# MLA decode scores over the cached latents computed from split hi/lo operands

A Trainium2 kernel in raw Bass, reviewed for correctness before it was run.

## The reference

~~~python
import math
import jax
import jax.numpy as jnp
from jax import lax
import numpy as np
D_MODEL = 2048
BATCH = 1
SEQ = 256
DEPTH = 1
DEC_BATCH = 1
DEC_SEQ = 64
PAST_LEN = 512
CHUNK = 64
Q_BLOCK = 128
EPS = 1e-6
NEG_INF = -1e30
D_FF = 5632
DA_HEADS = 8
DA_HALF = 64
DA_HEAD_DIM = 2 * DA_HALF
DA_WIDTH = DA_HEADS * DA_HEAD_DIM
MLA_HEADS = 8
Q_LORA = 512
KV_LORA = 256
QK_NOPE = 128
QK_ROPE = 64
QK_HEAD = QK_NOPE + QK_ROPE
V_HEAD = 128
MLA_WIDTH = MLA_HEADS * V_HEAD
MIX_WIDTH = DA_WIDTH + MLA_WIDTH
IN_COLS = 3 * DA_WIDTH + Q_LORA + KV_LORA + QK_ROPE
ROPE_THETA = 10000.0
kernel_name = "hymba_diffattn_mla_macaron_stream"
def _rmsnorm(x, g):
    xf = x.astype(jnp.float32)
    y = xf * lax.rsqrt(jnp.mean(xf * xf, axis=-1, keepdims=True) + EPS)
    return (y * g.astype(jnp.float32)).astype(x.dtype)
def _swiglu(x, w_gate, w_up, w_down):
    return (jax.nn.silu(x @ w_gate) * (x @ w_up)) @ w_down
def _alibi_slopes(n):
    return jnp.asarray(np.array([2.0 ** (-8.0 * (i + 1) / n) for i in range(n)], np.float32))
def _rope(x, pos):
    half = x.shape[-1] // 2
    inv = ROPE_THETA ** (-jnp.arange(half, dtype=jnp.float32) / half)
    ang = pos.astype(jnp.float32)[:, None] * inv[None, :]
    cos = jnp.cos(ang)[:, None, :]
    sin = jnp.sin(ang)[:, None, :]
    xf = x.astype(jnp.float32)
    x1, x2 = xf[..., :half], xf[..., half:]
    return jnp.concatenate([x1 * cos - x2 * sin, x1 * sin + x2 * cos], axis=-1).astype(x.dtype)
def _chunk_mask(qpos, kpos):
    return (kpos[None, :] // CHUNK) <= (qpos[:, None] // CHUNK)
def _diff_attn_core(q, qpos, k, v, kpos, lam, slopes):
    mask = _chunk_mask(qpos, kpos)
    dist = jnp.abs(qpos[:, None] - kpos[None, :]).astype(jnp.float32)
    bias = -slopes[:, None, None] * dist[None]
    scale = DA_HALF ** -0.5
    def probs(qa, ka):
        s = jnp.einsum("bqhd,bkhd->bhqk", qa, ka, preferred_element_type=jnp.float32) * scale + bias
        return jax.nn.softmax(jnp.where(mask, s, NEG_INF), axis=-1)
    a = probs(q[..., :DA_HALF], k[..., :DA_HALF]) - lam * probs(q[..., DA_HALF:], k[..., DA_HALF:])
    return jnp.einsum("bhqk,bkhd->bqhd", a.astype(v.dtype), v)
def _mla_core(q, qpos, k, v, kpos):
    mask = _chunk_mask(qpos, kpos)
    s = jnp.einsum("bqhd,bkhd->bhqk", q, k, preferred_element_type=jnp.float32) * (QK_HEAD ** -0.5)
    p = jax.nn.softmax(jnp.where(mask, s, NEG_INF), axis=-1)
    return jnp.einsum("bhqk,bkhd->bqhd", p.astype(v.dtype), v)
def _attend(fn, q, qpos, blocked):
    if not blocked:
        return fn(q, qpos)
    B, T = q.shape[0], q.shape[1]
    nb = T // Q_BLOCK
    qb = jnp.moveaxis(q.reshape((B, nb, Q_BLOCK) + q.shape[2:]), 1, 0)
    pb = qpos.reshape(nb, Q_BLOCK)
    out = lax.map(lambda a: fn(a[0], a[1]), (qb, pb))
    return jnp.moveaxis(out, 0, 1).reshape((B, T) + out.shape[3:])
def _token_mix(h, qpos, past, w_in, lq1, lk1, lq2, lk2, da_subln, q_norm, w_uq,
               kv_norm, w_ukv, w_out, layer_idx, blocked):
    B, T, _ = h.shape
    z = h @ w_in
    o1, o2, o3 = DA_WIDTH, 2 * DA_WIDTH, 3 * DA_WIDTH
    o4, o5 = o3 + Q_LORA, o3 + Q_LORA + KV_LORA
    da_q = z[..., :o1].reshape(B, T, DA_HEADS, DA_HEAD_DIM)
    da_k = z[..., o1:o2].reshape(B, T, DA_HEADS, DA_HEAD_DIM)
    da_v = z[..., o2:o3].reshape(B, T, DA_HEADS, DA_HEAD_DIM)
    c_q = z[..., o3:o4]
    c_kv = _rmsnorm(z[..., o4:o5], kv_norm)
    k_r = _rope(z[..., o5:][:, :, None, :], qpos)[:, :, 0, :]
    q_m = (_rmsnorm(c_q, q_norm) @ w_uq).reshape(B, T, MLA_HEADS, QK_HEAD)
    q_m = jnp.concatenate([q_m[..., :QK_NOPE], _rope(q_m[..., QK_NOPE:], qpos)], axis=-1)
    if past is None:
        k_all, v_all, ckv_all, kr_all = da_k, da_v, c_kv, k_r
        kpos = qpos
    else:
        ck, cv, cckv, ckr = past
        k_all = jnp.concatenate([ck, da_k], axis=1)
        v_all = jnp.concatenate([cv, da_v], axis=1)
        ckv_all = jnp.concatenate([cckv, c_kv], axis=1)
        kr_all = jnp.concatenate([ckr, k_r], axis=1)
        kpos = jnp.arange(ck.shape[1] + T, dtype=jnp.int32)
    Tk = k_all.shape[1]
    lam_init = 0.8 - 0.6 * math.exp(-0.3 * layer_idx)
    lam = (jnp.exp(jnp.sum(lq1.astype(jnp.float32) * lk1.astype(jnp.float32)))
           - jnp.exp(jnp.sum(lq2.astype(jnp.float32) * lk2.astype(jnp.float32))) + lam_init)
    slopes = _alibi_slopes(DA_HEADS)
    out_da = _attend(lambda qb, pb: _diff_attn_core(qb, pb, k_all, v_all, kpos, lam, slopes),
                     da_q, qpos, blocked)
    out_da = _rmsnorm(out_da, da_subln) * (1.0 - lam_init)
    kv = (ckv_all @ w_ukv).reshape(B, Tk, MLA_HEADS, QK_NOPE + V_HEAD)
    k_m = jnp.concatenate(
        [kv[..., :QK_NOPE], jnp.broadcast_to(kr_all[:, :, None, :], (B, Tk, MLA_HEADS, QK_ROPE))], axis=-1)
    v_m = kv[..., QK_NOPE:]
    out_mla = _attend(lambda qb, pb: _mla_core(qb, pb, k_m, v_m, kpos), q_m, qpos, blocked)
    merged = jnp.concatenate([out_da.reshape(B, T, DA_WIDTH), out_mla.reshape(B, T, MLA_WIDTH)], axis=-1)
    return merged @ w_out, (da_k, da_v, c_kv, k_r)
def _trunk(x, qpos, caches, w, blocked):
    (ffn1_norm, ffn1_w_gate, ffn1_w_up, ffn1_w_down, mix_norm, w_in,
     lq1, lk1, lq2, lk2, da_subln, q_norm, w_uq, kv_norm, w_ukv, w_out,
     ffn2_norm, ffn2_w_gate, ffn2_w_up, ffn2_w_down, final_norm) = w
    states = []
    for l in range(DEPTH):
        x = x + 0.5 * _swiglu(_rmsnorm(x, ffn1_norm[l]), ffn1_w_gate[l], ffn1_w_up[l], ffn1_w_down[l])
        past = None if caches is None else (caches[0][l], caches[1][l], caches[2][l], caches[3][l])
        y, st = _token_mix(_rmsnorm(x, mix_norm[l]), qpos, past, w_in[l], lq1[l], lk1[l], lq2[l], lk2[l],
                           da_subln[l], q_norm[l], w_uq[l], kv_norm[l], w_ukv[l], w_out[l], l, blocked)
        x = x + y
        x = x + 0.5 * _swiglu(_rmsnorm(x, ffn2_norm[l]), ffn2_w_gate[l], ffn2_w_up[l], ffn2_w_down[l])
        states.append(st)
    y = _rmsnorm(x, final_norm)
    new_state = tuple(jnp.stack([s[i] for s in states], axis=0) for i in range(4))
    return y, new_state
def setup_inputs(seed: int = 0) -> dict:
    key = jax.random.key(seed)
    ks = jax.random.split(key, 32)
    f32 = jnp.float32
    L = DEPTH
    def nrm(k, shape, scale=1.0):
        return jax.random.normal(k, shape, f32) * scale
    def gain(k, n):
        return 1.0 + 0.05 * nrm(k, (L, n))
    return {
        "x_prompt": nrm(ks[0], (BATCH, SEQ, D_MODEL)),
        "x_sample": nrm(ks[1], (DEC_BATCH, DEC_SEQ, D_MODEL)),
        "cache_da_k": nrm(ks[2], (L, DEC_BATCH, PAST_LEN, DA_HEADS, DA_HEAD_DIM)),
        "cache_da_v": nrm(ks[3], (L, DEC_BATCH, PAST_LEN, DA_HEADS, DA_HEAD_DIM)),
        "cache_mla_ckv": nrm(ks[4], (L, DEC_BATCH, PAST_LEN, KV_LORA)),
        "cache_mla_krope": nrm(ks[5], (L, DEC_BATCH, PAST_LEN, QK_ROPE)),
        "ffn1_norm": gain(ks[6], D_MODEL),
        "ffn1_w_gate": nrm(ks[7], (L, D_MODEL, D_FF), D_MODEL ** -0.5),
        "ffn1_w_up": nrm(ks[8], (L, D_MODEL, D_FF), D_MODEL ** -0.5),
        "ffn1_w_down": nrm(ks[9], (L, D_FF, D_MODEL), D_FF ** -0.5),
        "mix_norm": gain(ks[10], D_MODEL),
        "w_in": nrm(ks[11], (L, D_MODEL, IN_COLS), D_MODEL ** -0.5),
        "da_lambda_q1": nrm(ks[12], (L, DA_HALF), 0.1),
        "da_lambda_k1": nrm(ks[13], (L, DA_HALF), 0.1),
        "da_lambda_q2": nrm(ks[14], (L, DA_HALF), 0.1),
        "da_lambda_k2": nrm(ks[15], (L, DA_HALF), 0.1),
        "da_subln": gain(ks[16], DA_HEAD_DIM),
        "mla_q_norm": gain(ks[17], Q_LORA),
        "mla_w_uq": nrm(ks[18], (L, Q_LORA, MLA_HEADS * QK_HEAD), Q_LORA ** -0.5),
        "mla_kv_norm": gain(ks[19], KV_LORA),
        "mla_w_ukv": nrm(ks[20], (L, KV_LORA, MLA_HEADS * (QK_NOPE + V_HEAD)), KV_LORA ** -0.5),
        "w_out": nrm(ks[21], (L, MIX_WIDTH, D_MODEL), MIX_WIDTH ** -0.5),
        "ffn2_norm": gain(ks[22], D_MODEL),
        "ffn2_w_gate": nrm(ks[23], (L, D_MODEL, D_FF), D_MODEL ** -0.5),
        "ffn2_w_up": nrm(ks[24], (L, D_MODEL, D_FF), D_MODEL ** -0.5),
        "ffn2_w_down": nrm(ks[25], (L, D_FF, D_MODEL), D_FF ** -0.5),
        "final_norm": 1.0 + 0.05 * nrm(ks[26], (D_MODEL,)),
    }
def reference(x_prompt, x_sample, cache_da_k, cache_da_v, cache_mla_ckv, cache_mla_krope,
              ffn1_norm, ffn1_w_gate, ffn1_w_up, ffn1_w_down, mix_norm, w_in,
              da_lambda_q1, da_lambda_k1, da_lambda_q2, da_lambda_k2, da_subln,
              mla_q_norm, mla_w_uq, mla_kv_norm, mla_w_ukv, w_out,
              ffn2_norm, ffn2_w_gate, ffn2_w_up, ffn2_w_down, final_norm):
    w = (ffn1_norm, ffn1_w_gate, ffn1_w_up, ffn1_w_down, mix_norm, w_in,
         da_lambda_q1, da_lambda_k1, da_lambda_q2, da_lambda_k2, da_subln,
         mla_q_norm, mla_w_uq, mla_kv_norm, mla_w_ukv, w_out,
         ffn2_norm, ffn2_w_gate, ffn2_w_up, ffn2_w_down, final_norm)
    pos_p = jnp.arange(x_prompt.shape[1], dtype=jnp.int32)
    y_prompt, st_p = _trunk(x_prompt, pos_p, None, w, True)
    past_len = cache_da_k.shape[2]
    pos_s = past_len + jnp.arange(x_sample.shape[1], dtype=jnp.int32)
    y_sample, st_s = _trunk(x_sample, pos_s,
                            (cache_da_k, cache_da_v, cache_mla_ckv, cache_mla_krope), w, False)
    new_da_k_p, new_da_v_p, new_ckv_p, new_kr_p = st_p
    new_da_k_s, new_da_v_s, new_ckv_s, new_kr_s = st_s
    return (y_prompt, y_sample, new_da_k_p, new_da_v_p, new_ckv_p, new_kr_p,
            new_da_k_s, new_da_v_s, new_ckv_s, new_kr_s)
_drawn_inputs = setup_inputs
def setup_inputs(seed=0):
    import zlib
    import numpy as np
    out = dict(_drawn_inputs(seed))
    spreads = {}
    factors = {'cache_mla_krope': 2.711, 'da_lambda_q2': 8.0, 'mla_q_norm': 8.0, 'ffn2_norm': 3.25}
    for name, (base, spread) in spreads.items():
        noise = np.random.default_rng([zlib.crc32(name.encode()), seed]).standard_normal(out[name].shape)
        drawn = base * np.exp(spread * noise) if base else spread * noise
        out[name] = jnp.asarray(drawn.astype(out[name].dtype))
    for name, factor in factors.items():
        out[name] = (out[name] * factor).astype(out[name].dtype)
    return out
~~~

## The kernel before

This version passed the check below.

Parts that the change does not touch are left out, as marked.

~~~python
from contextlib import ExitStack
import numpy as np
import concourse.bass as bass
from concourse import mybir
F32 = mybir.dt.float32
F32R = mybir.dt.float32r
ALU = mybir.AluOpType
ACT = mybir.ActivationFunctionType
AX_X = mybir.AxisListType.X
P = 128
D = 2048
KT = D // P
SEQ = 256
DEC = 64
T = SEQ + DEC
PAST = 512
CHUNK = 64
KEYS = PAST + DEC
F = 5632
UC = 512
UK = 4
PARTS = F // UC
HEADS = 8
DH = 128
HALF = 64
QL = 512
KVL = 256
ROPE = 64
QKH = DH + ROPE
ROPE_THETA = 10000.0
EPS = 1e-6
LAM_INIT = 0.2
JOB_CC, JOB_CTOK, JOB_KV = 6, 9, 12
DA_SCALE = HALF ** -0.5
MLA_SCALE = QKH ** -0.5
NEG = -1e30
BIG = 1e30
SLOPES = [2.0 ** (-8.0 * (i + 1) / HEADS) for i in range(HEADS)]
HB = 4
RAW_SLOTS = 4
SPLIT_SLOTS = 2
TOK = [(0, P), (P, P), (SEQ, DEC)]
NTOK = T + PAST
Y_JOBS = [(j, t, r0, rows) for j in range(4) for t, (r0, rows) in enumerate(TOK)]
C_ID, C_STACK, C_SWAP = 0, 128, 192
C_COS, C_SIN, C_DIST, C_DISTS, C_ALL = 320, 640, 960, 1344, 1920
G_F1, G_MIX, G_F2, G_FIN, G_SUB, G_Q, G_KV, G_ALL = 0, 16, 32, 48, 64, 65, 69, 71
FFN_UNITS, FFN_GROUPS = 12 * PARTS, 6 * PARTS
U_Z = FFN_UNITS
U_OA = U_Z + 32
U_UQ = U_OA + 4
U_OA2 = U_UQ + 3
U_UKV = (U_OA2 + 2, U_OA2 + 4)
U_OA3 = (U_OA2 + 3, U_OA2 + 5)
U_OB = U_OA2 + 6
U_F2 = U_OB + 8
U_END = U_F2 + FFN_UNITS
GR_Z = FFN_GROUPS
GR_OA = GR_Z + 8
GR_UQ = GR_OA + 2
GR_ROPE = GR_UQ + 3
GR_OA2 = GR_ROPE + 1
GR_OA3 = GR_OA2 + 1
GR_OB = GR_OA3 + 1
GR_F2 = GR_OB + 8
H_STEPS = PARTS - 1 + 4
Z_COLS = [0, 1024, 2048, 512, 1536, 2560, 3072, 3584]
Z_WIDTH = [UC] * 7 + [KVL + ROPE]
Z_TILE = [3, 0, 1, 2]
W_ALL = 15488
X_TOK, S_ROWS, S_LROWS = 0, 11904, 12032
F_GS, F_H, F_SQ, F_ACC, F_V, F_T = 6144, 7424, 8704, 9984, 11264, 11584
# ... lines 73 to 75 left out
SQ = 32
M_QN, M_QR, M_KN, M_WUV, M_VM, M_KR, M_P, M_AT = 0, 2560, 3840, 5120, 7168, 10752, 11584, 12992
M_CQ, M_CKV, M_KRAW, M_SQ, M_V, M_Y, M_T, M_CTOK = 0, 3840, 4480, 4800, 6080, 6400, 6720, 11584
M_QABS, M_QRD = 14400, 14976
M_SQ2, M_CCT, M_CCKV, M_CKR, M_RT = 7168, 8704, 9728, 12608, 13120
M_WUKT, M_OLAT = M_P, M_AT + 768
M_CNEW, M_CTNEW = 8192, 8320
JOB_HB = 9
J_UKT, J_K, J_QABS, J_V = (0, 1), (2, 3, 5, 6), 4, (7, 8)
PW, DPW = 1344, 1408
PH = SEQ + P
SEGS = [(0, SEQ), (PH, SEQ), (SEQ, P), (PH + SEQ, P), (2 * PH, KEYS)]
KV_COLS = [(0, 0, KVL + ROPE), (KVL + ROPE, KVL, ROPE)]
Y_TOK = 0
Y_FIRST = 8
def build(nc, x_prompt, x_sample, cache_k, cache_v, cache_ckv, cache_kr,
# ... lines 92 to 97 left out
    with ctx:
        def sb(name, shape, dt):
            return ctx.enter_context(nc.sbuf_tensor(name, shape, dt))
        def sem(name):
            return ctx.enter_context(nc.semaphore(name))
# ... lines 103 to 120 left out
        ps = ctx.enter_context(nc.psum_tensor("ps", [P, 8, 512], F32))
# ... lines 122 to 152 left out
        x_spread = sem("x_spread")
        x_rstd = sem("x_rstd")
        mov_hi_done = sem("mov_hi_done")
        mov_lo_done = sem("mov_lo_done")
        squared = sem("squared")
        sq_added = sem("sq_added")
        norm_folded = sem("norm_folded")
        sum_ready = sem("sum_ready")
        mean_ready = sem("mean_ready")
        root_ready = sem("root_ready")
        rstd_ready = sem("rstd_ready")
        silu_done = sem("silu_done")
        gate_scaled = sem("gate_scaled")
        up_tile = sem("up_tile")
        h_tile = sem("h_tile")
        h_hi_done = sem("h_hi_done")
        h_lo_done = sem("h_lo_done")
        job_ready = sem("job_ready")
        job_drained = sem("job_drained")
        ckt_ready = sem("ckt_ready")
        ktok_ready = sem("ktok_ready")
        qd_zero = sem("qd_zero")
        qd_set = sem("qd_set")
        scores_ready = sem("scores_ready")
        biased = sem("biased")
        max_ready = sem("max_ready")
        exp_done = sem("exp_done")
        rows_ready = sem("rows_ready")
        prompt_ready = sem("prompt_ready")
        at_ready = sem("at_ready")
        at_copied = sem("at_copied")
        fill_ready = sem("fill_ready")
        fill_drained = sem("fill_drained")
        pad_zero = sem("pad_zero")
        olat_ready = sem("olat_ready")
        olat_copied = sem("olat_copied")
        o_ready = sem("o_ready")
        o_split = sem("o_split")
        o_copied = sem("o_copied")
        o_hi_done = sem("o_hi_done")
        o_lo_done = sem("o_lo_done")
        lam_sq = sem("lam_sq")
        lam_sum = sem("lam_sum")
# ... lines 196 to 230 left out
        def wk(at, n, rows=slice(0, P)):
            return work[rows, at:at + n]
        def wk3(at, a, b, rows=slice(0, P)):
            return work[rows, at:at + a * b].rearrange("p (a b) -> p a b", a=a)
        def p_at(h):
# ... lines 236 to 260 left out
        def scores_half(hf):
            return 4 * (1 - hf)
        def job_bank(n):
            if n < JOB_CC:
                hf, t = n // 3, n % 3
# ... lines 266 to 270 left out
            hb, j = (n - JOB_KV) // JOB_HB, (n - JOB_KV) % JOB_HB
            return (4, 5, 6, 7, 3)[j] if j < J_K[2] else turned_half(HEADS + 2 * hb) + (0, 1, 2, 0)[j - J_K[2]]
        def ctok_at(t):
            return M_CTOK + T * t if t < 2 else M_CTNEW
        def pair_half(hb):
            return 4 * hb
        def turned_half(c):
            hb, second = (c - HEADS) // 2, c % 2
            return pair_half(hb) if second else 4 - pair_half(hb)
        def fill_bank(k):
            return 4 - pair_half(k // 4) + 3
        def over(ap, n):
            return ap.unsqueeze(1).to_broadcast([ap.shape[0], n, ap.shape[1]])
        def raw_value(n, i=0):
            more = sum(u <= n and u % RAW_SLOTS == n % RAW_SLOTS for u in range(U_UQ, U_UQ + 3))
            return 16 * (n // RAW_SLOTS + 1 + 3 * more) + (12 // RAW_SLOTS) * 16 * i
        R4 = over(rstd[:, :], 4)
        def unit_cols(buf, slot, at, width):
            return buf[:, slot, :].rearrange("p (k c) -> p k c", k=UK)[:, :, at:at + width]
        def latents(buf):
            return buf[:, :].rearrange("p (k t) -> p k t", k=2)
        def score_seg(at, width, b=0):
            if at >= 768:
                return ps[:, b + 2:b + 4, :].rearrange("p a b -> p (a b)")[:, at - 768:at - 768 + width]
            return ps[:, b + at // PH, at % PH:at % PH + width]
        def block_of(w, r0, c0, width=UC):
            return w[0, bass.ds(r0, UK * P), bass.ds(c0, width)].rearrange("(k p) c -> p k c", p=P)
        def squares(at, n, fb, h):
            part = wk(at, HB * SQ * n, slice(SQ * fb, SQ * fb + SQ))
            return part.rearrange("p (h b j) -> p h b j", h=HB, j=SQ)[:, h, :, :]
        def square_rows(dram, hf, fb, h):
            return dram[0, 0].rearrange("(b i) h d -> i h b d", i=SQ)[:, HB * hf + h, :, SQ * fb:SQ * fb + SQ]
        block = ctx.enter_context(nc.Block())
        @block.sync
        def _(sp):
            def load(n, i, src, width=UC):
                if n >= RAW_SLOTS:
                    sp.wait_ge(lo_done, n - RAW_SLOTS + 1 + 12 * i)
                if n - RAW_SLOTS in U_UKV:
                    sp.wait_ge(job_ready, JOB_KV + JOB_HB * U_UKV.index(n - RAW_SLOTS) + J_UKT[1] + 1)
                dst = raw[:, n % RAW_SLOTS, :].rearrange("p (k c) -> p k c", k=UK)[:, :, 0:width]
                sp.dma_start(dst, src).then_inc(raw_in[n % RAW_SLOTS], 16)
            sp.dma_start(tab[:, 0:C_STACK], table[:, 0:C_STACK]).then_inc(id_in, 16)
# ... lines 314 to 364 left out
            for z in range(8):
# ... lines 366 to 369 left out
                if z == 4:
                    sp.wait_ge(at_ready, HB)
                    sp.wait_ge(job_drained, 3)
                    cache_load(1)
            def out_load(n, rows, cols):
# ... lines 375 to 419 left out
        def _(pool):
# ... lines 421 to 435 left out
            def scale_gate(f, i):
                pool.wait_ge(silu_done, PARTS * f + 1 + i)
                pool.tensor_tensor(wk3(F_GS, 4, T), wk3(F_GS, 4, T), R4, ALU.mult).then_inc(gate_scaled, 1)
            def store_tokens(at, width, col, dst_prompt, dst_sample, stored):
                for t, (r0, rows) in enumerate(TOK):
                    dst = (dst_prompt[r0:r0 + rows, col:col + width] if t < 2
                           else dst_sample[:, col:col + width])
                    pool.dma_start(dst, wk(at[t], width, slice(0, rows))).then_inc(stored, 16)
            vp = v_prompt[0, 0].rearrange("s h d -> s (h d)")
            vs = v_sample[0, 0].rearrange("s h d -> s (h d)")
# ... lines 446 to 481 left out
        def _(act):
# ... lines 483 to 625 left out
            def first_part_hi(n, k):
# ... lines 627 to 632 left out
                cols = slice(UC * k, UC * k + UC)
                act.copy(w_hi[:, n % SPLIT_SLOTS, cols], raw[:, n, cols]).then_inc(first_hi if k < UK - 1 else hi_done, 1)
            def sum_x(t):
                rows = TOK[t][1]
# ... lines 637 to 657 left out
            for k in range(UK):
                act.wait_ge(x_lo, k + 1)
                act.copy(xT[:, k, :], ps[:, x_bank(k), 0:T]).then_inc(x_copied, 1)
            ffn(0, 0, 0)
            def z_steps(z):
# ... lines 663 to 676 left out
            def drain_job(n, dst, src):
                act.wait_ge(job_ready, n + 1)
                act.copy(dst, src).then_inc(job_drained, 1)
            def exps(c, src, p, scale):
                act.wait_ge(max_ready, c + 1)
# ... lines 682 to 703 left out
            for hf in range(2):
# ... lines 705 to 712 left out
                def da_copy(h):
# ... lines 714 to 716 left out
                    act.copy(wk(D_AT + 384, 512), ps[:, b + 1, :])
                    act.copy(wk(D_AT + 896, P), ps[:, b, 384:512]).then_inc(at_copied, 1)
                h0 = HB * hf
                da_copy(h0)
# ... lines 721 to 753 left out
            norm_root(4, M_V, M_Y, T)
            next_hi(U_OA + 2)
            act.wait_ge(n_out, 3)
            act.copy(h_hi[:, 0:4 * T], wk(M_CQ, 4 * T)).then_inc(n_hi, 1)
            next_hi(U_OA + 3)
            for t, (r0, rows) in enumerate(TOK):
                n = JOB_CTOK + t
                drain_job(n, wk(ctok_at(t), T, slice(0, rows)), ps[0:rows, job_bank(n), 0:T])
            act.wait_ge(job_drained, JOB_CTOK + 3)
            for t, (r0, rows) in enumerate(TOK):
                dc = ckv_prompt[0, 0, r0:r0 + rows, :] if t < 2 else ckv_sample[0, 0]
                dk = kr_prompt[0, 0, r0:r0 + rows, :] if t < 2 else kr_sample[0, 0]
                at = ctok_at(t)
                act.dma_start(dc, wk(at, KVL, slice(0, rows))).then_inc(ctok_stored, 16)
                act.dma_start(dk, wk(at + KVL, ROPE, slice(0, rows))).then_inc(ctok_stored, 16)
            for j in range(3):
                next_hi(U_UQ + j)
            next_hi(U_OA2)
            act.wait_ge(unit_used, U_UQ + 3)
            act.copy(latents(h_hi)[:, :, 0:SEQ], wk3(M_CKV, 2, T)[:, :, 0:SEQ]).then_inc(n_hi, 1)
            act.copy(wk3(M_CNEW, 2, DEC), wk3(M_CKV, 2, T)[:, :, SEQ:T]).then_inc(n_hi, 1)
            next_hi(U_OA2 + 1)
            def mla_exps(c):
                act.wait_ge(at_ready, c)
                exps(c, lambda a, w: score_seg(a, w, pair_half((c - HEADS) // 2)), M_P, MLA_SCALE)
            def mla_copy(c):
                act.wait_ge(at_ready, c + 1)
                b = turned_half(c)
                act.copy(wk3(M_AT, 2, 384), ps[:, b:b + 2, 0:384])
                act.copy(wk(M_AT + 768, 512), ps[:, b + 2, :])
                act.copy(wk(M_AT + 1280, P), ps[:, b, 384:512]).then_inc(at_copied, 1)
            def olat_copy(c):
                act.wait_ge(olat_ready, c - HEADS + 1)
                act.copy(wk(M_OLAT, 2 * P), ps[:, turned_half(c) + 2, 0:2 * P]).then_inc(olat_copied, 1)
            def mla_o_hi(c):
                act.wait_ge(o_ready, c + 1)
                j, b = 2 * c - HEADS, turned_half(c)
                act.copy(mov_hi[:, j:j + 2, :], ps[:, b:b + 2, 0:T]).then_inc(o_hi_done, 1)
            act.wait_ge(ctok_stored, 16 * 6)
            for hb in range(2):
                jk, c0 = JOB_KV + JOB_HB * hb, HEADS + 2 * hb
                def drain_k(hh):
                    n = jk + J_K[hh]
                    drain_job(n, wk(M_KN + SEQ * hh, SEQ), ps[:, job_bank(n), 0:SEQ])
                def drain_v(t):
                    n = jk + J_V[t]
                    drain_job(n, wk(M_VM + UC * t, UC), ps[:, job_bank(n), :])
                for a in range(2):
                    drain_job(jk + J_UKT[a], wk(M_WUKT + UC * a, UC), ps[:, job_bank(jk + J_UKT[a]), :])
                if hb == 0:
                    act.activation(tok[:, 11:12], tok[:, 10:11], ACT.Exp)
                else:
                    mla_o_hi(c0 - 1)
                drain_k(0)
                drain_k(1)
                drain_job(jk + J_QABS, wk(M_QABS, UC), ps[:, job_bank(jk + J_QABS), :])
                next_hi(U_UKV[hb])
                drain_k(2)
                drain_k(3)
                mla_exps(c0)
                drain_v(0)
                drain_v(1)
                mla_copy(c0)
                mla_exps(c0 + 1)
                next_hi(U_UKV[hb] + 1)
                olat_copy(c0)
                mla_o_hi(c0)
                mla_copy(c0 + 1)
                olat_copy(c0 + 1)
            next_hi(U_OB)
            mla_o_hi(HEADS + 3)
            next_hi(U_OB + 1)
            next_hi(U_OB + 2)
            next_hi(U_OB + 3)
            for q in range(4):
                next_hi(U_OB + 4 + q)
                if q > 0:
# ... lines 831 to 844 left out
        def _(dve):
# ... lines 846 to 850 left out
            def lo(n, i=0, cols=None):
                dve.wait_ge(hi_done, n + 1 + 12 * i)
                if cols is None:
                    dve.tensor_tensor(w_lo[:, n % SPLIT_SLOTS, :], raw[:, n % RAW_SLOTS, :],
                                      w_hi[:, n % SPLIT_SLOTS, :].bitcast(F32), ALU.subtract).then_inc(lo_done, 1)
                else:
                    for to, at, w in cols:
# ... lines 858 to 861 left out
            def next_lo(s, i=0):
                if s + 1 < U_END:
                    lo(s + 1, i, KV_COLS if U_Z + 28 <= s + 1 < U_Z + 32 else None)
            def moving_lo(e, q, col):
                dve.wait_ge(mov_hi_done, 4 * (e - 1) + q + 1)
                for j in range(4 * q, 4 * q + 4):
# ... lines 868 to 870 left out
            def newton(v, y, a, n):
# ... lines 872 to 874 left out
                return y, a
            def norm_mean(e, bank):
                dve.wait_ge(sq_added, 3 * (e - 1) + 3)
                link(dve.tensor_tensor(wk(F_ACC, 2 * T), wk(F_ACC, 2 * T), wk(F_ACC + 2 * T, 2 * T), ALU.add))
                dve.tensor_tensor(wk(F_ACC, T), wk(F_ACC, T), wk(F_ACC + T, T), ALU.add).then_inc(norm_folded, 1)
                dve.wait_ge(sum_ready, e)
                dve.tensor_scalar(wk(F_V, T), ps[:, bank, 0:T], 1.0 / D, EPS, ALU.mult, ALU.add).then_inc(mean_ready, 1)
            def norm_rest(e):
                dve.wait_ge(root_ready, e)
# ... lines 884 to 887 left out
            def ffn(f, u0, g0):
                def drain_gate(s, i, g):
                    dve.wait_ge(unit_used, s + 1 + 12 * i)
                    dve.tensor_tensor(wk3(F_GS, 4, T), bank4(g), R4, ALU.mult).then_inc(drained, 1)
                def drain_up_tile(i, k):
                    if k == 0:
# ... lines 894 to 900 left out
                def h_lows(i):
                    dve.wait_ge(h_hi_done, H_STEPS * f + 1 + i)
                    dve.tensor_tensor(h_lo[:, 0:4 * T], wk(F_H, 4 * T), h_hi[:, 0:4 * T].bitcast(F32),
                                      ALU.subtract).then_inc(h_lo_done, 1)
                def drain_down(s, i, g, q):
                    dve.wait_ge(unit_used, s + 1 + 12 * i)
# ... lines 907 to 963 left out
                def last_h_low(k):
                    sl = slice(T * k, T * k + T)
                    dve.wait_ge(h_hi_done, H_STEPS * f + PARTS + k)
                    dve.tensor_tensor(h_lo[:, sl], wk(F_H + T * k, T), h_hi[:, sl].bitcast(F32),
                                      ALU.subtract).then_inc(h_lo_done, 1)
                for k in range(3):
                    drain_up_tile(PARTS - 1, k)
# ... lines 971 to 1211 left out
            def o_lo(hf, at):
                dve.wait_ge(o_hi_done, hf + 1)
                sl = slice(4 * hf, 4 * hf + 4)
                dve.tensor_tensor(mov_lo[:, sl, :].rearrange("p a b -> p (a b)"), wk(at, 4 * T),
                                  mov_hi[:, sl, :].rearrange("p a b -> p (a b)").bitcast(F32),
                                  ALU.subtract).then_inc(o_lo_done, 1)
            def latent_fold(k, at, tiles):
                dve.wait_ge(n_sq, k)
                if tiles == 4:
                    link(dve.tensor_tensor(wk(at, 2 * T), wk(at, 2 * T), wk(at + 2 * T, 2 * T), ALU.add))
                dve.tensor_tensor(wk(at, T), wk(at, T), wk(at + T, T), ALU.add).then_inc(n_folded, 1)
            def latent_mean(k, bank, tiles):
                dve.wait_ge(n_sum, k)
                dve.tensor_scalar(wk(M_V, T), ps[:, bank, 0:T], 1.0 / (P * tiles), EPS, ALU.mult,
                                  ALU.add).then_inc(n_mean, 1)
            def latent_root(k):
# ... lines 1228 to 1230 left out
                link(dve.scalar_tensor_tensor(y, a, 1.5, y, ALU.add, ALU.mult))
            def latent_scale(at, tiles, col):
                y = wk(M_Y, T)
                for j in range(tiles):
# ... lines 1235 to 1266 left out
            dve.tensor_tensor(h_lo[:, 0:4 * T], wk(M_CQ, 4 * T), h_hi[:, 0:4 * T].bitcast(F32),
                              ALU.subtract).then_inc(n_lo, 1)
            next_lo(U_OA + 3)
            drain_out(U_OA + 3, GR_OA + 1, 1)
            for j in range(3):
                next_lo(U_UQ + j)
                dve.wait_ge(unit_used, U_UQ + j + 1)
                dve.tensor_copy(wk3((M_QR, M_QN, M_QN + 4 * T)[j], 4, T), bank4(GR_UQ + j)).then_inc(drained, 1)
            next_lo(U_OA2)
            dve.wait_ge(o_lo_done, 2)
            dve.memset(wk(M_CTNEW, KVL, slice(DEC, P)), 0.0).then_inc(pad_zero, 1)
            link(dve.memset(wk(M_QRD, 4 * P), 0.0))
            dve.wait_ge(swap_ready, 2)
            dve.tensor_tensor(wk3(M_RT, 4, T), bank4(GR_ROPE), over(sin, 4), ALU.mult).then_inc(drained, 1)
            link(dve.tensor_tensor(wk3(M_QR, 4, T), wk3(M_QR, 4, T), over(cos, 4), ALU.mult))
            dve.wait_ge(drained, GR_ROPE + 1)
            link(dve.tensor_tensor(wk(M_QR, 4 * T), wk(M_QR, 4 * T), wk(M_RT, 4 * T), ALU.add))
            for half in range(2):
                d = slice(ROPE * half, ROPE * half + ROPE)
                last = dve.tensor_copy(wk3(M_QRD, 4, P, d)[:, :, DEC * half:DEC * half + DEC],
                                       wk3(M_QR, 4, T, d)[:, :, SEQ:T])
            last.then_inc(roped, 1)
            dve.memset(wk(M_P + PW, P - DEC), 0.0).then_inc(pad_zero, 1)
            dve.wait_ge(n_hi, 2)
            dve.tensor_tensor(latents(h_lo)[:, :, 0:SEQ], wk3(M_CKV, 2, T)[:, :, 0:SEQ],
                              latents(h_hi)[:, :, 0:SEQ].bitcast(F32), ALU.subtract).then_inc(n_lo, 1)
            next_lo(U_OA2 + 1)
            drain_out(U_OA2 + 1, GR_OA2, 2)
            def mask_and_max(c):
                dve.wait_ge(scores_ready, c + 1)
                b = pair_half((c - HEADS) // 2)
                for end in (SEQ, PH):
                    hidden = ps[0:64, b:b + 2, end - 64:end]
                    ins = dve.tensor_scalar(hidden, hidden, NEG, None, ALU.add)
                link(ins)
                maxes(c, ps[:, b:b + 2, 0:PH], score_seg(2 * PH, KEYS, b), MLA_SCALE)
            def mla_scale(c):
                st = inverse_sums(c)
                dve.wait_ge(at_ready, c)
                for k, (a, w) in enumerate(SEGS):
                    ins = dve.tensor_scalar(wk(M_P + a, w), wk(M_P + a, w), st[:, 15 + k:16 + k], None, ALU.mult)
                ins.then_inc(rows_ready, 1)
            def drain_fill(k):
                dve.wait_ge(fill_ready, k + 1)
                x = xT[:, 12 + k % 4, :]
                dve.tensor_tensor(x, ps[:, fill_bank(k), 0:T], x, ALU.add).then_inc(
                    fill_drained if k < 7 else drained, 1)
            def mla_o_lo(c):
                dve.wait_ge(o_hi_done, c - HEADS + 3)
                j, b = 2 * c - HEADS, turned_half(c)
                dve.tensor_tensor(mov_lo[:, j:j + 2, :], ps[:, b:b + 2, 0:T], mov_hi[:, j:j + 2, :].bitcast(F32),
                                  ALU.subtract).then_inc(o_lo_done, 1)
            for hb in range(2):
                c0 = HEADS + 2 * hb
                if hb == 1:
                    mla_o_lo(c0 - 1)
                next_lo(U_UKV[hb])
                mask_and_max(c0)
                mla_scale(c0)
                drain_fill(4 * hb)
                mask_and_max(c0 + 1)
                drain_fill(4 * hb + 1)
                mla_scale(c0 + 1)
                next_lo(U_UKV[hb] + 1)
                drain_fill(4 * hb + 2)
                mla_o_lo(c0)
                drain_fill(4 * hb + 3)
            for j in range(8):
                next_lo(U_OB + j)
                if j == 0:
                    mla_o_lo(HEADS + 3)
                if j >= 6:
                    moving_lo(2, j - 6, G_F2)
                drain_out(U_OB + j, GR_OB + j, j % 4)
            ffn(1, U_F2, GR_F2)
            dve.wait_ge(tok_sum, 1)
            dve.tensor_scalar(tok[:, 0:3], ps[:, 3, 0:3 * P:P], 1.0 / D, EPS, ALU.mult, ALU.add).then_inc(tok_mean, 1)
            dve.wait_ge(tok_mean, 1)
# ... lines 1345 to 1357 left out
        def _(pe):
            def triple(out, w, x, first, last):
                pe.matmul(out, w[0], x[0], start=first, stop=False)
                pe.matmul(out, w[0], x[1], start=False, stop=False)
                return pe.matmul(out, w[1], x[0], start=False, stop=last)
            def unit(n, i, g, gi, moving, first, last, tiles=4, tile_ready=None, frees=False, between=None,
                     tile_done=None):
                if n > 3:
# ... lines 1366 to 1386 left out
            def hidden(k):
                return (h_hi[:, T * k:T * k + T], h_lo[:, T * k:T * k + T])
            def add_up(e, bank):
                pe.wait_ge(norm_folded, e)
                pe.matmul(ps[:, bank, 0:T], ones[:, :], wk(F_ACC, T), start=True, stop=True).then_inc(sum_ready, 1)
            def from_x(u, i, g, gi, e=None, tile_done=None):
                for q in range(4):
# ... lines 1394 to 1495 left out
            def z_unit(z, q):
# ... lines 1497 to 1523 left out
                if z == 7 and q == 2:
                    pe.wait_ge(drained, GR_Z + 7)
                    pe.wait_ge(cc_in, 16 * 3)
                    for kt in range(4):
                        ins = pe.transpose(ps[:, job_bank(JOB_CC), P * kt:P * kt + P], wk(M_CKR + P * kt, P), ident)
                    ins.then_inc(job_ready, 1)
            def z_group(z, q0=0):
                for q in range(q0, 4):
                    z_unit(z, q)
            def latent_sum(k, bank, at):
                pe.wait_ge(n_folded, k - 2)
                pe.matmul(ps[:, bank, 0:T], ones[:, :], wk(at, T), start=True, stop=True).then_inc(n_sum, 1)
            for hf in range(2):
                z_group(3 * hf, 1 if hf else 0)
                z_group(3 * hf + 1)
                def turn_tokens(n0, at):
                    for t, (r0, _) in enumerate(TOK):
                        if t == 2:
                            pe.wait_ge(job_drained, n0 + 1)
                        for hh in range(HB):
                            ins = pe.transpose(ps[:, job_bank(n0 + t), P * hh:P * hh + P],
                                               wk(at + T * hh + r0, P), ident)
                        ins.then_inc(job_ready, 1)
                def da_scores(h):
                    if h > HB * hf:
# ... lines 1549 to 1568 left out
                def da_transpose(h):
# ... lines 1570 to 1574 left out
                    for kt in range(4):
                        pe.transpose(ps[:, 4 * hf + 1, P * kt:P * kt + P], wk(p + 768 + P * kt, P), ident)
                    pe.transpose(ps[:, 4 * hf, 384:512], wk(p + 768 + PAST, P), ident).then_inc(at_ready, 1)
                def da_values(h):
                    pe.wait_ge(at_copied, h + 1)
                    if h == HB * hf:
                        pe.wait_ge(job_drained, 3 * hf + 3)
                        pe.wait_ge(cv_in, 16 * (hf + 1))
                    if h >= 2:
# ... lines 1584 to 1591 left out
                    pe.matmul(out[:, SEQ:SEQ + P], wk(D_VTOK + 2 * UC + hd, P), wk(D_AT + 896, P),
                              start=False, stop=True).then_inc(o_ready, 1)
                h0 = HB * hf
                da_scores(h0 + 1)
# ... lines 1596 to 1615 left out
            z_group(7)
            def out_unit(n, g, q, first=True, last=True, frees=False, between=None):
                unit(n, 0, g, 0, mov(q), first, last, frees=frees, between=between)
            swap = tab[:, C_SWAP:C_SWAP + P]
            pe.wait_ge(n_mean, 3)
            pe.wait_ge(job_drained, JOB_CC + 1)
            pe.wait_ge(o_lo_done, 2)
            out_unit(U_OA, GR_OA, 0, last=False)
# ... lines 1624 to 1626 left out
            for a in range(2):
                for kt in range(4):
                    ins = pe.transpose(ps[:, job_bank(JOB_CC + 1 + a), P * kt:P * kt + P],
                                       wk(M_CCKV + KVL * kt + P * a, P), ident)
                ins.then_inc(job_ready, 1)
            out_unit(U_OA + 1, GR_OA, 1, first=False)
            pe.wait_ge(n_mean, 4)
            pe.wait_ge(roped, 1)
            pe.wait_ge(job_drained, JOB_CTOK)
            out_unit(U_OA + 2, GR_OA + 1, 0, last=False)
            pe.wait_ge(drained, GR_OA + 1)
            pe.wait_ge(n_out, 4)
            for t, (r0, rows) in enumerate(TOK):
# ... lines 1640 to 1642 left out
                pe.matmul(ps[0:rows, b, KVL:KVL + ROPE], wk(M_KR + r0, rows), tab[:, C_ID:C_ID + ROPE],
                          start=True, stop=True).then_inc(job_ready, 1)
            out_unit(U_OA + 3, GR_OA + 1, 1, first=False)
            pe.wait_ge(job_drained, JOB_CTOK + 3)
            pe.wait_ge(n_lo, 1)
            for j in range(3):
# ... lines 1649 to 1659 left out
            def mla_scores(c):
                hb, pr = (c - HEADS) // 2, c - HEADS
                jk, b = JOB_KV + JOB_HB * hb, pair_half(hb)
                if pr % 2:
                    pe.wait_ge(exp_done, c)
                    pe.wait_ge(job_drained, jk + J_K[3] + 1)
                else:
                    pe.wait_ge(job_drained, jk + J_K[1] + 1)
                blocks = ((0, slice(P, SEQ), slice(0, SEQ)), (SEQ, slice(0, P), slice(0, P)))
                def qn(half, q):
                    return wk(M_QN + T * (2 * pr + half), T)[:, q]
                def kn(half, k):
                    return wk(M_KN + SEQ * (2 * (pr % 2) + half), SEQ)[:, k]
                def qabs(k):
                    return wk(M_QABS + 2 * P * k + P * (pr % 2), P)
                for half in range(2):
                    for at, q, k in blocks:
                        pe.matmul(ps[:, b + half, at:at + k.stop], qn(half, q), kn(half, k), start=(at == 0), stop=False,
                                  skip_group_check=True)
                for at, q, k in blocks:
                    for half in range(2):
                        d = slice(64 * half, 64 * half + 64)
                        pe.matmul(ps[:, b + half, at:at + k.stop], wk(M_QR + T * pr, T, d)[:, q],
                                  wk(M_KR, NTOK, d)[:, k], start=False, stop=True, skip_group_check=True)
                if pr % 2 == 0:
                    pe.wait_ge(job_drained, jk + J_QABS + 1)
                qrd = wk(M_QRD + P * pr, P)
                for bank, width, lat, kr in ((2, PAST, M_CCT, M_KR + T), (3, DEC, M_CNEW, M_KR + SEQ)):
                    for k in range(2):
                        pe.matmul(ps[:, b + bank, 0:width], qabs(k), wk(lat + width * k, width), start=(k == 0), stop=False)
                    ins = pe.matmul(ps[:, b + bank, 0:width], qrd, wk(kr, width), start=False, stop=True)
                ins.then_inc(scores_ready, 1)
            def mla_transpose(c):
                pe.wait_ge(rows_ready, c + 1)
                b = turned_half(c)
                for half in range(2):
                    for col, at in ((0, PH * half + SEQ), (P, PH * half), (SEQ, PH * half + P)):
                        pe.transpose(ps[:, b + half, col:col + P], wk(M_P + at, P), ident)
                for kt in range(4):
                    pe.transpose(ps[:, b + 2, P * kt:P * kt + P], wk(M_P + 768 + P * kt, P), ident)
                pe.transpose(ps[:, b, 384:512], wk(M_P + 768 + PAST, P), ident).then_inc(at_ready, 1)
            def mla_values(c):
                pe.wait_ge(at_copied, c + 1)
                b = turned_half(c)
                for k in range(2):
                    for kt in range(4):
                        pe.matmul(ps[:, b + 2, P * k:P * k + P], wk(M_CCKV + KVL * kt + P * k, P),
                                  wk(M_AT + 768 + P * kt, P), start=(kt == 0), stop=False)
                    ins = pe.matmul(ps[:, b + 2, P * k:P * k + P], wk(M_CTNEW + P * k, P), wk(M_AT + 1280, P),
                                    start=False, stop=True)
                ins.then_inc(olat_ready, 1)
# ... lines 1711 to 1726 left out
            for hb in range(2):
# ... lines 1728 to 1737 left out
                def ukt_job(a):
                    j = jk + J_UKT[a]
                    for hh in range(2):
                        for k in range(2):
                            ins = pe.transpose(ps[:, job_bank(j), 2 * P * hh + P * k:2 * P * hh + P * k + P],
                                               raw[:, n % RAW_SLOTS, 1024 * k + 256 * (2 * a + hh):
                                                   1024 * k + 256 * (2 * a + hh) + P], ident)
                    ins.then_inc(job_ready, 1)
                def key_job(hh):
                    j = jk + J_K[hh]
# ... lines 1748 to 1751 left out
                    for k in range(2):
                        c = (latents(h_hi)[:, k, 0:SEQ], latents(h_lo)[:, k, 0:SEQ])
                        ins = triple(ps[:, job_bank(j), 0:SEQ], wslice(k, hh), c, k == 0, k == 1)
                        if hb == 1 and hh == 0 and k == 0:
                            ins.then_inc(unit_used, 1)
                    ins.then_inc(job_ready, 1)
                def lowered_queries():
                    j = jk + J_QABS
                    if hb == 0:
                        pe.wait_ge(drained, GR_OA2 + 1)
                    pe.wait_ge(job_drained, jk + J_UKT[1] + 1)
                    for hh in range(HB):
                        for k in range(2):
                            ins = pe.matmul(ps[:, job_bank(j), 2 * P * k + DEC * hh:2 * P * k + DEC * hh + DEC],
                                            wk(M_WUKT + 2 * P * hh + P * k, P),
                                            wk(M_QN + T * (HB * hb + hh) + SEQ, DEC), start=True, stop=True)
                    ins.then_inc(job_ready, 1)
                def value_job(t):
                    j, t0 = jk + J_V[t], P * t
                    if t == 1:
                        pe.wait_ge(job_drained, jk + J_K[2] + 1)
                    for k in range(2):
                        c = (latents(h_hi)[:, k, t0:t0 + P], latents(h_lo)[:, k, t0:t0 + P])
# ... lines 1775 to 1777 left out
                        ins = triple(out, c, wv, k == 0, k == 1)
                    ins.then_inc(job_ready, 1)
                def fill(m):
                    k, n = 4 * hb + m, U_OA3[hb]
# ... lines 1782 to 1805 left out
                mla_scores(c0 + 1)
                pe.wait_ge(job_drained, jk + JOB_HB)
                mla_transpose(c0)
                fill(1)
# ... lines 1810 to 1840 left out
            pe.wait_ge(sq_tile, 4)
            token_sums(last_sq(3), False, True).then_inc(tok_sum, 1)
            for n in range(12):
                if n in (0, 3, 6):
# ... lines 1845 to 1865 left out
_INS = ["x_prompt", "x_sample", "cache_da_k", "cache_da_v", "cache_mla_ckv", "cache_mla_krope",
# ... lines 1867 to 1870 left out
_OUTS = [(1, SEQ, D), (1, DEC, D),
         (1, 1, SEQ, HEADS, DH), (1, 1, SEQ, HEADS, DH), (1, 1, SEQ, KVL), (1, 1, SEQ, ROPE),
         (1, 1, DEC, HEADS, DH), (1, 1, DEC, HEADS, DH), (1, 1, DEC, KVL), (1, 1, DEC, ROPE)]
def kernel(**inputs):
# ... lines 1875 to 1879 left out
    args = [nc.dram_tensor(name, a.shape, F32, kind="ExternalInput").ap() for name, a in arrays.items()]
    args += [nc.dram_tensor(f"out_{i}", shape, F32, kind="ExternalOutput").ap() for i, shape in enumerate(_OUTS)]
# ... lines 1882 to 1885 left out
~~~

## The change

The score matmuls of the absorbed decode queries against the 512 cached latents ran as plain fp32. The change splits both operands into a rounded high part and a remainder, so that these matmuls run as the same three-pass `triple` used elsewhere. The cached latents are split once into spare columns of `h_hi`/`h_lo`. The absorbed queries are split once per half into tiles 12 and 13 of `mov_hi`/`mov_lo`, which are idle until the outputs of head pair 10 are written. Four new semaphores, `cct_hi`, `cct_lo`, `qabs_hi` and `qabs_lo`, order the splits against the tensor engine.

~~~diff
--- before.py
+++ after.py
@@ -170,8 +170,12 @@
         job_ready = sem("job_ready")
         job_drained = sem("job_drained")
         ckt_ready = sem("ckt_ready")
         ktok_ready = sem("ktok_ready")
+        cct_hi = sem("cct_hi")
+        cct_lo = sem("cct_lo")
+        qabs_hi = sem("qabs_hi")
+        qabs_lo = sem("qabs_lo")
         qd_zero = sem("qd_zero")
         qd_set = sem("qd_set")
         scores_ready = sem("scores_ready")
         biased = sem("biased")
@@ -288,8 +292,12 @@
         def unit_cols(buf, slot, at, width):
             return buf[:, slot, :].rearrange("p (k c) -> p k c", k=UK)[:, :, at:at + width]
         def latents(buf):
             return buf[:, :].rearrange("p (k t) -> p k t", k=2)
+        def cached(buf):
+            return latents(buf)[:, :, SEQ:SEQ + PAST]
+        def lowered(buf):
+            return buf[:, 12:14, :].rearrange("p a b -> p (a b)")[:, 0:UC]
         def score_seg(at, width, b=0):
             if at >= 768:
                 return ps[:, b + 2:b + 4, :].rearrange("p a b -> p (a b)")[:, at - 768:at - 768 + width]
             return ps[:, b + at // PH, at % PH:at % PH + width]
@@ -771,8 +779,10 @@
             next_hi(U_OA2)
             act.wait_ge(unit_used, U_UQ + 3)
             act.copy(latents(h_hi)[:, :, 0:SEQ], wk3(M_CKV, 2, T)[:, :, 0:SEQ]).then_inc(n_hi, 1)
             act.copy(wk3(M_CNEW, 2, DEC), wk3(M_CKV, 2, T)[:, :, SEQ:T]).then_inc(n_hi, 1)
+            act.wait_ge(job_drained, JOB_CC + 3)
+            act.copy(cached(h_hi), wk3(M_CCT, 2, PAST)).then_inc(cct_hi, 1)
             next_hi(U_OA2 + 1)
             def mla_exps(c):
                 act.wait_ge(at_ready, c)
                 exps(c, lambda a, w: score_seg(a, w, pair_half((c - HEADS) // 2)), M_P, MLA_SCALE)
@@ -805,8 +815,10 @@
                 else:
                     mla_o_hi(c0 - 1)
                 drain_k(0)
                 drain_k(1)
+                act.wait_ge(job_ready, jk + J_QABS + 1)
+                act.copy(lowered(mov_hi), ps[:, job_bank(jk + J_QABS), :]).then_inc(qabs_hi, 1)
                 drain_job(jk + J_QABS, wk(M_QABS, UC), ps[:, job_bank(jk + J_QABS), :])
                 next_hi(U_UKV[hb])
                 drain_k(2)
                 drain_k(3)
@@ -1290,8 +1302,11 @@
             dve.wait_ge(n_hi, 2)
             dve.tensor_tensor(latents(h_lo)[:, :, 0:SEQ], wk3(M_CKV, 2, T)[:, :, 0:SEQ],
                               latents(h_hi)[:, :, 0:SEQ].bitcast(F32), ALU.subtract).then_inc(n_lo, 1)
             next_lo(U_OA2 + 1)
+            dve.wait_ge(cct_hi, 1)
+            dve.tensor_tensor(cached(h_lo), wk3(M_CCT, 2, PAST), cached(h_hi).bitcast(F32),
+                              ALU.subtract).then_inc(cct_lo, 1)
             drain_out(U_OA2 + 1, GR_OA2, 2)
             def mask_and_max(c):
                 dve.wait_ge(scores_ready, c + 1)
                 b = pair_half((c - HEADS) // 2)
@@ -1319,8 +1334,11 @@
             for hb in range(2):
                 c0 = HEADS + 2 * hb
                 if hb == 1:
                     mla_o_lo(c0 - 1)
+                dve.wait_ge(qabs_hi, hb + 1)
+                dve.tensor_tensor(lowered(mov_lo), ps[:, job_bank(JOB_KV + JOB_HB * hb + J_QABS), :],
+                                  lowered(mov_hi).bitcast(F32), ALU.subtract).then_inc(qabs_lo, 1)
                 next_lo(U_UKV[hb])
                 mask_and_max(c0)
                 mla_scale(c0)
                 drain_fill(4 * hb)
@@ -1682,12 +1700,20 @@
                         pe.matmul(ps[:, b + half, at:at + k.stop], wk(M_QR + T * pr, T, d)[:, q],
                                   wk(M_KR, NTOK, d)[:, k], start=False, stop=True, skip_group_check=True)
                 if pr % 2 == 0:
                     pe.wait_ge(job_drained, jk + J_QABS + 1)
+                    pe.wait_ge(qabs_lo, hb + 1)
+                    pe.wait_ge(cct_lo, 1)
                 qrd = wk(M_QRD + P * pr, P)
                 for bank, width, lat, kr in ((2, PAST, M_CCT, M_KR + T), (3, DEC, M_CNEW, M_KR + SEQ)):
                     for k in range(2):
-                        pe.matmul(ps[:, b + bank, 0:width], qabs(k), wk(lat + width * k, width), start=(k == 0), stop=False)
+                        if width == PAST:
+                            col = 2 * P * k + P * (pr % 2)
+                            q2 = [lowered(m)[:, col:col + P] for m in (mov_hi, mov_lo)]
+                            triple(ps[:, b + bank, 0:width], q2, [cached(h)[:, k, :] for h in (h_hi, h_lo)], k == 0, False)
+                        else:
+                            pe.matmul(ps[:, b + bank, 0:width], qabs(k), wk(lat + width * k, width), start=(k == 0),
+                                      stop=False)
                     ins = pe.matmul(ps[:, b + bank, 0:width], qrd, wk(kr, width), start=False, stop=True)
                 ins.then_inc(scores_ready, 1)
             def mla_transpose(c):
                 pe.wait_ge(rows_ready, c + 1)
~~~

## The check

The check is the build for the chip, then a run in the instruction-level simulator with its race detector on. The run must end, and the outputs must be finite and agree with the reference within bounds. The ways it can end:

A. it passes
B. a data race: two accesses to the same memory (SBUF, PSUM or DRAM) that nothing orders, a PSUM bank conflict among them
C. a semaphore race: a wait that different increments can meet, or an increment or clear that is not ordered with a wait and can change what the wait sees
D. deadlock or hang: instructions wait on each other for ever, whether the build finds the cycle, the simulator stops, or the run times out
E. NaN or inf turns up in an output or on the way
F. wrong values: finite, but they differ from the reference by more than the check allows
G. a read of memory that was never written or still holds another tile's data, or an access out of bounds
H. the build refuses the kernel: no space, an operand or instruction that the hardware rules do not allow, or a check of the builder such as low-precision accumulation
I. the chip stops the program with an error

## The review, before the run

**PSUM bank of the absorbed queries (least trusted).** `job_bank(JOB_KV + JOB_HB * hb + J_QABS)` has j = 4, so it is bank 3 in both halves.

- ACT reads the bank with `act.copy(lowered(mov_hi), ps[...]).then_inc(qabs_hi, 1)`. It reads all 512 columns again at once with `drain_job(jk + J_QABS, wk(M_QABS, UC), ...)`.
- DVE waits only on `qabs_hi >= hb + 1`, which the first copy raises, and then reads the same 512 columns on all 128 partitions for `lowered(mov_lo)`.
- Nothing orders this DVE read against ACT's second read. DVE does not wait for `job_drained` jk+5, and ACT does not wait for `qabs_lo`.
- In half 0, DVE is normally parked on the wait. `lowered_queries` needs `drained >= GR_OA2 + 1`, DVE's preceding step, so DVE has little left before the wait. Its read starts as ACT starts the second copy. Each is a 512-column access lasting over half a microsecond, so they overlap.

Both accesses are reads, so no data hazard exists. The Trainium skill's PSUM page nevertheless counts read against read, on one bank and quadrant by two engines, as a collision.

The older code appears to respect this. In the prologue, `act.wait_ge(x_lo, k + 1)` stands before ACT's copy of `x_bank(k)` into `xT`. No data reason for that wait is visible. After `mla_o_hi(c0)`, ACT's next PSUM reads are in the other half while `mla_o_lo(c0)` reads. The new code is the only visible place where ACT rereads a bank just handed to DVE.

**Later writers of bank 3: ordered where visible.** In half 0, `mla_scores(8)` writes banks 2 and 3 after `pe.wait_ge(qabs_lo, hb + 1)` and the `job_drained` wait. In half 1, scores use banks 4–7. Fills use bank 3 and appear to follow the scores; part of that order is not shown.

**`mov` tiles 12–13: safe.** `mla_o_hi(10)` writes j = 12..13. ACT reaches it after `mla_exps(11)`, whose `max_ready` follows `scores_ready` 12, so every lowered-query read is finished. `mla_o_lo(10)` follows `mask_and_max(11)`. The half-1 splits follow the scores of pair 9 in the same way. The z units finished with these tiles earlier, and output fills should use tiles 0–7.

**`h_hi`/`h_lo`: safe if wide enough.** The cached slice needs t >= 768. The declaration is not shown. The explicit `h_hi[:, 0:4 * T]` slices suggest a buffer wider than 1280, and 2·NTOK gives t = 832. The columns overlap those read by the UQ units. ACT has waited `unit_used >= U_UQ + 3`, and DVE follows through `n_hi` and `cct_hi`. Key and value jobs read only columns 0:SEQ. FFN2 overwrites the buffers after the last MLA outputs.

**`M_CCT`: safe.** It spans 8704..9728. `M_VM` now ends at 8192 and the new-token rows at 8640. ACT has already waited `job_drained` 12, so the new wait for 9 is already met.

**Counts: safe.** `cct_*` rise once and are waited at 1. `qabs_*` rise once per half and are waited at hb+1. Each has one incrementing engine.

**Deadlock: none found.** ACT waits for the same `job_ready` value as the drain that follows. The DVE wait precedes `next_lo(U_UKV[hb])`, matching ACT's order of query copies before `next_hi(U_UKV[hb])`. The query job does not depend on that low half.

**Shapes and numerics: safe.** `col = 2 * P * k + P * (pr % 2)` matches `qabs`. The first pass starts the group and the fp32 rope matmul stops it, over the same 512 columns. Dropping lo·lo costs about fp32 rounding. Outputs and remainders follow the established split pattern.

The remaining doubt is whether the detector counts two unordered reads of one bank as a conflict.

A 0.25, B 0.62, C 0.01, D 0.02, E 0.01, F 0.03, G 0.02, H 0.03, I 0.01.

Forecast: B

## The result

The version failed with a data race.

~~~text
PsumBankConflict: PSUM bank conflict (core 0): DVE READ(ps) and the earlier Activation READ(ps) both use PSUM bank 3, partitions 0-31, and nothing orders them: the earlier instruction is Activation instruction #370 and engine DVE is only synchronized with Activation instructions through #369. Two engines may not access one 2048-byte PSUM bank within the same 32-partition quadrant at the same time, reads included and whether or not their bytes overlap (here partitions 0-127 on Activation and 0-127 on DVE): the bank is one single-ported RAM per partition and the hardware does not arbitrate. On trn2 the NEFF runs to completion and NRT reports TRAINIUM_NC_ERROR_TYPE_PSUM_COLLISION (NRT_EXEC_COMPLETED_WITH_ERR, code 1004), a colliding read can return corrupted data and a colliding Activation or DVE write is mostly dropped; measured for every pairing of a PE write, an Activation read or write and a DVE read or write in one block, clean across quadrants and across banks. Order the two with a semaphore wait, or put them on different banks. (neuron-cc's scheduler fences such pairs, in a pass concourse does not run; Tile serializes the accesses to each PSUM bank.)
Prior Instruction I-1131 : ACT TensorCopy wait:S[job_ready]>=17 out=[dt.float32@work_set+14400:[[15488, 128], [1, 512]]] in=[dt.float32@ps_set+1536:[[4096, 128], [1, 512]]]  update:S[job_drained]++1
Current Instruction I-2194 : DVE TensorTensor wait:S[qabs_hi]>=1 out=[dt.float32r@mov_lo_set+3840:[[5120, 128], [1, 512]]] in=[dt.float32@ps_set+1536:[[4096, 128], [1, 512]], dt.float32@mov_hi_set+3840:[[5120, 128], [1, 512]]] op=AluOpType.subtract  update:S[qabs_lo]++1
~~~

## The repair

A later version passed the same check. Against the failing version:

~~~diff
--- before.py
+++ after.py
@@ -810,21 +810,21 @@
                     drain_job(n, wk(M_VM + UC * t, UC), ps[:, job_bank(n), :])
                 for a in range(2):
                     drain_job(jk + J_UKT[a], wk(M_WUKT + UC * a, UC), ps[:, job_bank(jk + J_UKT[a]), :])
                 if hb == 0:
                     act.activation(tok[:, 11:12], tok[:, 10:11], ACT.Exp)
                 else:
                     mla_o_hi(c0 - 1)
                 drain_k(0)
                 drain_k(1)
-                act.wait_ge(job_ready, jk + J_QABS + 1)
-                act.copy(lowered(mov_hi), ps[:, job_bank(jk + J_QABS), :]).then_inc(qabs_hi, 1)
                 drain_job(jk + J_QABS, wk(M_QABS, UC), ps[:, job_bank(jk + J_QABS), :])
+                act.wait_ge(job_drained, jk + J_QABS + 1)
+                act.copy(lowered(mov_hi), wk(M_QABS, UC)).then_inc(qabs_hi, 1)
                 next_hi(U_UKV[hb])
                 drain_k(2)
                 drain_k(3)
                 mla_exps(c0)
                 drain_v(0)
                 drain_v(1)
                 mla_copy(c0)
                 mla_exps(c0 + 1)
                 next_hi(U_UKV[hb] + 1)
@@ -1330,19 +1330,19 @@
                 dve.wait_ge(o_hi_done, c - HEADS + 3)
                 j, b = 2 * c - HEADS, turned_half(c)
                 dve.tensor_tensor(mov_lo[:, j:j + 2, :], ps[:, b:b + 2, 0:T], mov_hi[:, j:j + 2, :].bitcast(F32),
                                   ALU.subtract).then_inc(o_lo_done, 1)
             for hb in range(2):
                 c0 = HEADS + 2 * hb
                 if hb == 1:
                     mla_o_lo(c0 - 1)
                 dve.wait_ge(qabs_hi, hb + 1)
-                dve.tensor_tensor(lowered(mov_lo), ps[:, job_bank(JOB_KV + JOB_HB * hb + J_QABS), :],
+                dve.tensor_tensor(lowered(mov_lo), wk(M_QABS, UC),
                                   lowered(mov_hi).bitcast(F32), ALU.subtract).then_inc(qabs_lo, 1)
                 next_lo(U_UKV[hb])
                 mask_and_max(c0)
                 mla_scale(c0)
                 drain_fill(4 * hb)
                 mask_and_max(c0 + 1)
                 drain_fill(4 * hb + 1)
                 mla_scale(c0 + 1)
                 next_lo(U_UKV[hb] + 1)
~~~

## Which parts matter

Each of these was run through the same check:

- only the part of the repair at lines 819 to 822 (from `act.wait_ge(job_ready, jk + J_QABS + 1)`) of the failing version: passed the check
- only the part of the repair at lines 1339 to 1339 (from `dve.tensor_tensor(lowered(mov_lo), ps[:, job_bank(JOB_KV + JOB_HB * hb`) of the failing version: failed with a data race ("RaceCondition: Single-core race (core 0) / READ(work) without proper synchronization with prior op WRITE(work) which is Activation instruction #370, but this READ is only synchronized with Activation instructions through #369. / Prior Instruction I-1131 : ACT TensorCopy wait:S[job_ready]>=17 out=[dt.float32@work_set+14400:[[15488, 128], [1, 512]]] in=[dt.float32@ps_set+1536:[[4096, 128], [1, 512]]]  update:S[job_drained]++1")

## Why

**The fault.** In ACT's half loop the change put two reads of the same PSUM bank back to back:

- `act.copy(lowered(mov_hi), ps[:, job_bank(jk + J_QABS), :]).then_inc(qabs_hi, 1)`
- `drain_job(jk + J_QABS, wk(M_QABS, UC), ps[:, job_bank(jk + J_QABS), :])`

The first read raises `qabs_hi`, so DVE is released while the second read is still to come. DVE waits only on `dve.wait_ge(qabs_hi, hb + 1)` and then reads the same bank for `lowered(mov_lo)`. It does not wait for `job_drained`, and ACT does not wait for `qabs_lo` before its second read.

**The numbers.** In half 0, `jk` is 12 and `J_QABS` is 4, so the job is number 16. The drain waits for `job_ready` 17, which is the `S[job_ready]>=17` of the prior instruction. Its output at `work_set+14400` is `M_QABS`. The job's bank is entry 4 of `(4, 5, 6, 7, 3)`, bank 3, and the printed offset 1536 is 3 × 512.

The current instruction is the DVE subtract with `S[qabs_hi]>=1`, also reading `ps_set+1536`. Its wait covers ACT through #369, the copy that raised `qabs_hi`. The drain is #370. Both accesses cover partitions 0-127 and all 512 columns of the bank. They are both reads, and the tool says it counts reads.

**What repairs it.** The ACT lines do, and alone they pass the check. The drain into `M_QABS` now comes first, and `act.wait_ge(job_drained, jk + J_QABS + 1)` waits until it is complete. The copy to `lowered(mov_hi)` then reads `wk(M_QABS, UC)` in SBUF and raises `qabs_hi`.

The existing DVE wait therefore now stands behind ACT's only read of bank 3 in this step. That orders the two accesses, so it is a cure and not a way around the checker. It holds with DVE still reading PSUM:

- ACT's next drains use other banks: 4, 5 and 6 in half 0, and 0, 1 and 2 in half 1.
- `mla_exps(c0)` reads bank 3 in half 0 only after `max_ready`, which DVE raises after its subtract.
- In half 0, PE waits for `qabs_lo` before it overwrites the bank with scores. In half 1 the scores use banks 4 to 7 and the fills write bank 3; part of the code that places the fills is not shown.

**What does not.** The DVE line, which changes the subtract's input to `wk(M_QABS, UC)`, fails on its own with a race on `work`. DVE then reads `M_QABS` after a wait that covers ACT only through #369, while #370 is the write of `M_QABS`. The missing order is the same; only the memory differs. With the ACT lines present this line is not needed to pass. It does remove the second engine's read of the bank.

**Not settled.** The tool stopped at half 0. The code of half 1 has the same shape, with `qabs_hi` 2 and the same bank, but no run shows a report there. Within the ACT part, the swap of order, the `job_drained` wait and the change of source were not run apart. The wait orders ACT's own write of `M_QABS` before its read. A smaller change to try would keep the old ACT order and add a DVE wait for `job_drained` at `JOB_KV + JOB_HB * hb + J_QABS + 1`. That is not run.

## On a chip

Yes, if the two reads overlap. The Trainium skill's PSUM page reports ScalarE-read against VectorE-read on one bank and quadrant raising `PSUM_COLLISION` (status 1004) in every measured execute, with colliding readers mostly getting wrong data. This kernel was not run on a chip, so how far its two reads overlap there is inferred from the code: DVE is released just as ACT's second read comes up.

## The review in hindsight

The review was right in letter, engines, bank and half. The deciding step was to ask what `qabs_hi` does not cover: "DVE waits only on `qabs_hi >= hb + 1`, which the first copy raises", followed by "Nothing orders this DVE read against ACT's second read." It did not stop at the absence of a data hazard, and took the PSUM page's rule that two reads by two engines also collide.

Comparing the new lines with the `x_lo` wait in the prologue and with the halves used after `mla_o_hi(c0)` gave a second sign that the older code kept the two engines apart.

It left open whether the detector counts two unordered reads. The tool's message settles that with "reads included". No real flaw shows in the steps that carried the forecast.

## What to carry to other kernels

When one PSUM bank is handed to a second engine by a semaphore, check that no access of the first engine to that bank, reads included, follows the instruction raising it until the second engine's access is ordered before that one. A read placed after the increment is not covered by the wait, even if it looks like part of the same drain. Where a split needs the value twice, draining the bank once to SBUF, waiting for that drain and raising the hand-over semaphore afterwards passed here. Moving only the consumer to the SBUF copy did not, because the semaphore was still raised too early.
